# A change to a kernel

A Trainium2 kernel in raw Bass. Each change is traced through the code before it is run; then its result is given, and at the end why.

## The inputs

From the reference program:

~~~python
D_MODEL = 1024
BATCH = 1
SEQ = 128
DEPTH = 2
DEC_BATCH = 1
DEC_SEQ = 512
PAST_LEN = 128
GRID_W = 64
HEAD_DIM = 64
A_HEADS = 8
A_KV_HEADS = 2
WINDOW = 128
ATTN_BLOCK = 128
B_HEADS = 4
CONV_W = 5
GDN_CHUNK = 64
C_HEADS = 4
HGRN_CHUNK = 64
D_A = A_HEADS * HEAD_DIM
D_KV = A_KV_HEADS * HEAD_DIM
D_B = B_HEADS * HEAD_DIM
D_C = C_HEADS * HEAD_DIM
D_MIX = D_A + D_B + D_C
D_IN = (D_A + 2 * D_KV) + (4 * D_B + 4 * B_HEADS) + 5 * D_C
D_FF = 2816
N_EXPERTS = 8
TOP_K = 2
EXPERT_FF = 1024
ROPE_THETA = 10000.0
NORM_EPS = 1e-5
MASK_VALUE = -1e30
TINY = 1e-30
F32 = jnp.float32
kernel_name = 'hybrid_flow_backbone_step'
~~~

The reference program's inputs, by name, type and shape:

~~~text
x_prompt: float32 [1, 128, 1024]
x_sample: float32 [1, 512, 1024]
cache_k: float32 [1, 2, 128, 2, 64]
cache_v: float32 [1, 2, 128, 2, 64]
state_gdn: float32 [1, 2, 2, 4, 64, 64]
state_hgrn: float32 [1, 2, 2, 4, 64, 64]
c: float32 [1, 1024]
c_ctx: float32 [1024]
w_mod: float32 [2, 1024, 6144]
b_mod: float32 [2, 6144]
w_in: float32 [2, 1024, 3088]
conv_w: float32 [2, 5, 768]
attn_sink: float32 [2, 8]
gdn_a_log: float32 [2, 2, 4]
gdn_dt_bias: float32 [2, 2, 4]
gdn_norm_w: float32 [2, 64]
hgrn_lb: float32 [2, 2, 256]
hgrn_norm_w: float32 [2, 64]
w_out: float32 [2, 1024, 1024]
ln_g: float32 [2, 2, 1024]
ln_b: float32 [2, 2, 1024]
ffn_w1: float32 [1, 1024, 2816]
ffn_w3: float32 [1, 1024, 2816]
ffn_w2: float32 [1, 2816, 1024]
moe_router: float32 [1, 1024, 8]
moe_router_b: float32 [1, 8]
moe_w1: float32 [1, 8, 1024, 1024]
moe_w3: float32 [1, 8, 1024, 1024]
moe_w2: float32 [1, 8, 1024, 1024]
~~~

## The kernel

This version passes the check below. Parts that the changes do not touch are left out, as marked.

~~~python
from contextlib import ExitStack
import numpy as np
import concourse.bass as bass
from concourse import mybir
ALU = mybir.AluOpType
ACT = mybir.ActivationFunctionType
F32 = mybir.dt.float32
F16 = mybir.dt.float16
BF16 = mybir.dt.bfloat16
AX_X = mybir.AxisListType.X
P = 128
D = 1024
KT = D // P
LAT = 512
CTX = 128
NT = LAT + CTX
# ... lines 17 to 30 left out
SIDE = {5: ["l20"], 6: ["l21"], 7: ["l22"], 8: ["l23"], 16: ["gate"]}
SIDE.update({10 + t: [f"kv{t}"] for t in range(5)})
SLOTS = 4
MT = 17
MQ = 4
MS = MT * MQ
ALPHA = (2.0 * DEPTH) ** 0.25
ATT_SCALE = HD ** -0.5
# ... lines 39 to 46 stand in the diff
for _n, _w in _WIDTH:
    CONST_AT[_n] = (_at, _w)
    _at += _w
NCONST = _at
NRES = CONST_AT["cos"][0]
def constant_table():
    t = np.zeros((P, NCONST), np.float32)
    def put(name, a):
        o, w = CONST_AT[name]
        t[:, o:o + w] = np.asarray(a, np.float32).reshape(P, w)
    put("ident", np.eye(P))
    put("mean", np.full((P, 1), 1.0 / D))
    i = np.arange(P)
    put("blk", (i[:, None] // HD) == (i[None, :] // HD))
    rot = np.zeros((P, P))
    for m in range(P):
        if m % 32 < 16:
            rot[m + 16, m] = -1.0
        else:
            rot[m - 16, m] = 1.0
    put("rot", rot)
    inv = np.float32(10000.0) ** (-np.arange(16, dtype=np.float32) * np.float32(2.0) / np.float32(32))
    tok = np.arange(LAT)
    pos = np.where(((i % HD) // 32 == 0)[:, None], (tok // 64)[None, :], (tok % 64)[None, :]).astype(np.float32)
    ang = (pos * inv[i % 16][:, None]).astype(np.float32)
    put("cos", np.cos(ang))
    put("sin", np.sin(ang))
    a, b = i[:, None], i[None, :]
    hg = np.zeros((P, 8, P))
    mk = np.zeros((P, 8, P))
    for lev in range(LEV):
# ... lines 78 to 80 left out
        hg[:, lev] = np.where(right, (a > mid) & (a <= b), (a > b) & (a <= mid))
        mk[:, lev] = (a // (2 * s) == b // (2 * s)) & ((a % (2 * s)) < s) & right
    hg[:, 7] = a <= b
    mk[:, 7] = a == b
    put("hg", np.stack([hg, hg[::-1, :, ::-1]], 1))
    mk = np.stack([mk, mk[::-1, :, ::-1]], 1)[:, :, NEAR]
    pairs = mk.reshape(2, 64, 2, 6, 2, 64)
    pairs = np.concatenate([pairs[b_, :, :, :, b_] for b_ in range(2)]).transpose(0, 2, 1, 3)
    put("wide", pairs[:, 1:5] * np.array([-1.0, 1.0, 1.0, 1.0]).reshape(1, 4, 1, 1))
    put("first", np.concatenate([pairs[:, 0].reshape(P, P), pairs[:, 5, 0]], 1))
    mk = mk.reshape(4, 32, 2, 6, 4, 32)
    put("near", np.concatenate([mk[b_, :, :, :, b_] for b_ in range(4)]))
    put("rev", np.stack([a > b, a < b], 1))
    zero = np.zeros((P, P))
    before = np.where(b >= a, 0.0, -1e30)
    after = np.where(b <= a, 0.0, -1e30)
# ... lines 97 to 103 stand in the diff
    return 4 if n == 4 else (n if d == 0 else 3 - n)
def cv_col(c):
    return c * P + (2 if c == 4 else 0)
MOD_AT = {j: i for i, j in enumerate(("q3", "ka", "va", "f0b", "f1b", "b0", "b1", "b2", "b3", "b4", "b5", "gb0", "gb1", "ib",
                                     "ckt", "gc0"))}
TURN_AT = {"f1b": 0, "b3": 1, "gb1": 2, "qc0": 3}
MOD_FETCH = {"f0": (0,), "f1": (1, 2), "b0": (3,), "b1": (4, 5), "b2": (6, 7), "ba": (8, 9), "i": (10, 11), "gc": (12,),
               "qc": (13, 14, 15)}
TURN_UNIT = {3: 4, 6: 5, 9: 6, 13: 7, 16: 8, 19: 9}
def mod_pieces(x):
    return tuple(range(16 + 6 * x // 5, 16 + 6 * (x + 1) // 5))
def mod_piece(i):
    if i < 16:
        return 0, i + 8
    return 1, i - 16 + (4 if 32 <= i < 36 else -4 if i >= 36 else 0)
def mod_job(x):
    if x.startswith("*mp"):
        l, i = mod_piece(int(x[3:]))
        return f"{l}.mp{i}"
    l, i = mod_piece(4 * int(x[3:]))
    return f"{l}.mt{i // 4}"
def psum_plan():
    names = ["cT"] + [f"0.mp{i}" for i in range(4)] + ["par", "0.mt0"] + [f"0.mp{i}" for i in range(4, 8)] + ["0.mt1"]
    names += [f"xt{t}" for t in range(TT)]
    loops = {}
    for l in range(DEPTH):
        units = [f"{n}_{t}" for n in range(5) for t in range(4)]
        j = [f"q{t}" for t in range(4)] + ["ka", "va", "f0a", "f0b", "f1a", "f1b"] + [f"b{t}" for t in range(6)]
        j += ["gb0", "gb1", "ba", "ia", "ib", "kout", "ckt"] + [f"rot{t}" for t in range(5)]
        j += ["gc0", "gc1", "qc0"]
        if l == 0:
            j = [y for x in j for y in [x] + [f"*mt{TURN_AT[x]}" for _ in "1" if x in TURN_AT]
                 + [f"*mp{MOD_AT[x]}" for _ in "1" if x in MOD_AT]]
        j += ["S" + units[0], "S" + units[1], "qc1"]
        for x in range(len(units)):
            if x + 2 < len(units):
                j.append("S" + units[x + 2])
            j.append("T" + units[x])
            if l == 0:
                j += ["*mp" + str(i) for i in mod_pieces(x)]
            if x:
                j.append("O" + units[x - 1])
            if l == 0 and x in TURN_UNIT:
                j.append("*mt" + str(TURN_UNIT[x]))
                j += ["g2r"] * (x == 16)
            j += SIDE.get(x, [])
        j.append("O" + units[-1])
# ... lines 151 to 174 left out
        while sum(":" not in (x or "") for x in names) % SLOTS:
            names.append(None)
# ... lines 177 to 194 left out
def weight_plan():
    names, loops = [], {}
    for l in range(DEPTH):
        j = ["qa0", "qa1", "kv", "f0", "f1", "b0", "b1", "b2", "gb", "ba", "i", "gc", "qc"]
        for x in j:
            names.append(f"{l}.{x}")
            if l == 0 and x in MOD_FETCH:
                names += ["%d.mod%d" % mod_piece(i) for i in MOD_FETCH[x]]
        if l == 0:
            for i in range(16, 40):
                names.append("%d.mod%d" % mod_piece(i))
# ... lines 206 to 208 left out
        while len(names) % 3:
            names.append(None)
# ... lines 211 to 213 left out
    for n, name in enumerate(names):
# ... lines 215 to 222 left out
        if "mod" not in name:
            if not name.endswith("ffn"):
                split[name] = len(order)
            order.append(name)
    return plan, base, [n for n in names if n], split, split_base
def release(l, what):
    if what.startswith("wo"):
        return f"{l}.wo{2 * int(what[2]) + 1}"
    return f"{l}." + {"qa0": "q1", "qa1": "q3", "kv": "va", "b0": "b1", "b1": "b3", "b2": "b5",
                      "gb": "gb1", "ba": "ba", "f0": "f0b", "f1": "f1b", "i": "ib", "qc": "qc1", "gc": "gc1"}[what]
def backbone_kernel(nc, x_prompt, x_sample, cache_k, cache_v, state_gdn, state_hgrn, c, c_ctx, w_mod, b_mod, w_in,
                    conv_w, attn_sink, gdn_a_log, gdn_dt_bias, gdn_norm_w, hgrn_lb, hgrn_norm_w, w_out, ln_g, ln_b,
                    ffn_w1, ffn_w3, ffn_w2, moe_router, moe_router_b, moe_w1, moe_w3, moe_w2, table,
# ... lines 236 to 245 left out
    with ctx:
        where = [(nc.sbuf_base + 31) // 32 * 32]
        def sb(name, shape):
            t = nc.alloc_sbuf_tensor_at(name, shape, F32, offset=where[0])
            ADDR[name] = where[0]
            where[0] += (int(np.prod(shape[1:])) * 4 + 31) // 32 * 32
# ... lines 252 to 265 left out
        va = sb("va", [P, TT, P])
# ... lines 267 to 274 left out
        par = sb("par", [P, 3 * P])
# ... lines 276 to 283 left out
        modrow = sb("modrow", [P, 1024])
# ... lines 285 to 296 left out
        HG = ADDR["const"] + 4 * CONST_AT["hg"][0]
# ... lines 298 to 300 left out
        yb = [over("yb0", [P, D], ADDR["modrow"]), over("yb1", [P, D], SPARE)]
        sgate = over("sgate", [P, 2, 256], SPARE + 4096)
        aT = over("aT", [P, 3, 512], ADDR["va"], F16)
        aval = over("aval", [P, 2, 256], ADDR["va"] + 3072)
# ... lines 305 to 311 left out
        hot = over("hot", [P, TT, P], ADDR["const"] + 4 * (CONST_AT["blk"][0] + 6), F16)
        iota = over("iota", [P, P], ADDR["const"] + 4 * (CONST_AT["blk"][0] + 6 + TT * P // 2))
# ... lines 314 to 317 left out
        def mem(t, at, *shape):
            v = t[:, at:at + int(np.prod(shape))]
            if len(shape) == 2:
                return v.rearrange("p (a b) -> p a b", a=shape[0])
            if len(shape) == 3:
                return v.rearrange("p (a b c) -> p a b c", a=shape[0], b=shape[1])
            return v
        def cst(name, *shape):
            o, w = CONST_AT[name]
            return mem(const, o, *(shape + (w // int(np.prod(shape)),)))
        def parts(v, *shape):
            h = v.bitcast(F16)
            n = int(np.prod(shape))
# ... lines 331 to 334 left out
        lnm = [mem(const, CONST_AT["hg"][0] + 32 * i, 2, KT, 2) for i in range(3)]
        lnr = mem(const, CONST_AT["hg"][0] + 96, 3, 2, KT)
        ident, blk, rot, am, tie = (cst(n) for n in ("ident", "blk", "rot", "am", "tie"))
# ... lines 338 to 340 left out
        mean = cst("mean").broadcast_to([P, P])
        hg, rev = cst("hg", 2, 8), cst("rev", 2)
        inc = hg[:, :, 7]
# ... lines 344 to 364 left out
        FFN_AT = PADN + CVN + 6 * NT + TT * 768 - 3 * 2048
        SPLIT_FFN = [mem(mix, FFN_AT + 2048 * i, 2048) for i in range(3)]
        cosT, sinT = mem(arena, 4096, LAT), mem(arena, 4096 + LAT, LAT)
        spare = mem(const, CONST_AT["room"][0], CONST_AT["room"][1])
        MOD0 = [mem(mix, 0, KT, 1024)[:, :, 256 * i:256 * i + 256] for i in range(4)]
        MOD0 += [mem(hTf, 0, KT, 512)[:, :, 256 * i:256 * i + 256] for i in range(2)]
        MOD0 += [mem(arena, KT * NT, KT, 256), mem(const, CONST_AT["hg"][0], KT, 256)]
# ... lines 372 to 377 stand in the diff
        a_s = [mem(arena, 1024 * i, 2, 512) for i in (0, 1, 4)]
        a_pT = [mem(arena, 2048 + 1024 * i, 2, 512) for i in range(2)]
        lf2 = mem(extra, 0, TT * 512)
        sqb = mem(mix, 0, 4, CVW)
        rsb = [mem(mix, 4 * CVW + CVW * i, CVW) for i in range(2)]
        vaf = va[:, :, :].rearrange("p t n -> p (t n)")
        osq, osqL, osqC = mem(spare, 0, 2, NT), mem(mix, 2048, 2, NT)[:, :, 0:LAT], mem(mix, 3328, 2, P)
        ors, orsL, orsC = mem(spare, 1280, NT), [mem(spare, 1280, LAT), vaf[:, 0:LAT]], mem(spare, 1792, 2, P)
        oat = [mem(spare, 1024 + P * i, P) for i in range(4)]
        oa2 = parts(hTf[:, 0:4 * NT], 4, NT)
        og2, oh2 = ([v.bitcast(F16).rearrange("p (t n) -> p t n", t=2)[:, :, i * NT:(i + 1) * NT] for i in range(2)]
                    for v in (spare[:, 0:2 * NT], mix[:, 2048:2048 + 2 * NT]))
# ... lines 390 to 408 left out
        Tt64 = [mem(spare, 512 * i, 8, 64) for i in range(2)]
        Wc = [mem(spare, 1024 + 512 * i, 8, 64) for i in range(2)]
# ... lines 411 to 423 left out
        hg16 = modrow[:, :].bitcast(F16).rearrange("p (d v i) -> p d v i", d=2, v=8)
# ... lines 425 to 466 left out
        class Lane:
# ... lines 468 to 477 left out
            def full(self, job):
                slot, turn = PS[job]
                self.eng.wait_ge(ps_full[slot], turn + 1)
                return ps[:, slot]
            def free(self, ins, job):
                slot, turn = PS[job]
                ins.then_inc(ps_free[slot], 1)
                self.eng.wait_ge(ps_free[slot], turn + 1)
            def done(self, job):
                slot, turn = PS[job]
                self.eng.wait_ge(ps_free[slot], turn + 1)
        def wpiece(slot, n=256):
            return wbuf[:, slot, 0:8 * n].rearrange("p (k n) -> p k n", k=KT)
        IN_PIECES = ["qa0", "qa1", "kv", "f0", "f1", "b0", "b1", "b2", "gb", "i", "gc", "qc"]
# ... lines 492 to 524 left out
        groups = ((0, 0, LAT), (1, LAT, NT))
        PIECES = ((0, slice(0, 128)), (0, slice(128, 320)), (0, slice(320, LAT)), (1, slice(LAT, NT)))
        def norm_of(l, i):
            return (i - 1 if l == 0 else 2), (24, 32, l) if i == 1 else (0, 8, l + 1)
        def window(n):
            if n == 4:
                return None, 0, P, LAT, None, ()
# ... lines 532 to 536 left out
        def _(sp):
            HEAD, HG0, HG1 = CONST_AT["blk"][0], CONST_AT["hg"][0], CONST_AT["room"][0]
            def constants(a, b, to):
                sp.dma_start(const[:, a:b], table[:, a:b]).then_inc(sg[to], 16)
# ... lines 541 to 548 left out
            def freed(slot):
# ... lines 550 to 554 left out
                elif what.startswith("mod"):
                    bank, turn = PS[f"{l}.mp{what[3:]}"]
# ... lines 557 to 559 left out
            def fetch(name):
# ... lines 561 to 581 left out
                else:
                    off = {"kv": OFF_KV, "b0": OFF_B, "b1": OFF_B + 256, "b2": OFF_B + 512, "gb": OFF_GB, "f0": OFF_F,
# ... lines 584 to 592 left out
            blank = table[:, CONST_AT["zero"][0]:CONST_AT["zero"][0] + D]
# ... lines 594 to 675 left out
        def _(pool):
# ... lines 677 to 686 left out
            for l in range(DEPTH):
# ... lines 688 to 692 left out
                pool.dma_start(mem(arena, 4096, 2 * LAT), table[:, NRES:NRES + 2 * LAT]).then_inc(sg["rope_in"], 16)
# ... lines 694 to 703 left out
                pool.dma_start(new_v[0, l].rearrange("t g d -> t (g d)"), va[:, 4, :]).then_inc(sg["out_done"], 16)
# ... lines 705 to 807 left out
                L.do(g.tensor_tensor(osqL, hT[:, 6:8, 0:LAT], hT[:, 6:8, 0:LAT], ALU.mult), "o_sq")
# ... lines 809 to 862 left out
        def _(act):
            L = Lane(act, "act_chain")
            a = nc.scalar
            def copy(dst, src, job=None, scale=1.0):
                ins = a.activation(dst, src, ACT.Copy, scale=scale)
                L.free(ins, job) if job else L.do(ins)
# ... lines 869 to 871 left out
                act.wait_ge(w_full[slot], 64 * (turn + 1))
                L.do(a.activation(wpiece(slot, n), wpiece(slot, n), ACT.Copy, scale=WS))
                if before:
                    L.full(release(l, before))
                L.do(a.activation(split_parts(what)[0], wpiece(slot, n), ACT.Copy), "w_hi")
            def tokens_in(t):
                copy(xT[:, :, t * P:(t + 1) * P], L.full(f"xt{t}").rearrange("p (k i) -> p k i", k=KT), f"xt{t}")
# ... lines 879 to 890 stand in the diff
                      (rows[0:32, 1, :], ln_g.rearrange("l i (k p) -> (l i k) p", p=P)),
                      (rows[32:64, 1, :], ln_b.rearrange("l i (k p) -> (l i k) p", p=P)),
                      (rows[64:124, 1, :], conv_w.rearrange("l w (t p) -> (l w t) p", p=P))]
            par_in += [(rows[2 * i:2 * i + 2, 2, f * HD:(f + 1) * HD], w)
                       for i, w in enumerate((gdn_norm_w, hgrn_norm_w)) for f in range(2)]
            par_in += [(sink[:, :], attn_sink.rearrange("l h -> (l h)").partition_broadcast(P)),
                       (alog[:, :], gdn_a_log.rearrange("l d h -> (l d h)").partition_broadcast(P)),
                       (dtb[:, :], gdn_dt_bias.rearrange("l d h -> (l d h)").partition_broadcast(P)),
# ... lines 899 to 918 stand in the diff
                    tokens_in(t + 1)
                upper_h(t)
            upper(0, "qa1")
            for l in range(DEPTH):
                J = lambda name: f"{l}.{name}"
                if l:
                    act.wait_ge(sg["out_done"], OUTS * l)
                for t in range(4):
                    if t == 2:
# ... lines 928 to 939 stand in the diff
                    L.do(a.activation(wr2[0], wr[:, :, :], ACT.Copy), "wr_hi")
                    L.do(a.activation(lbrow, lbrow, ACT.Exp))
                    L.do(a.activation(alog[:, :], alog[:, :], ACT.Exp), "lb_exp")
                for h in range(2):
                    for part, t0, t1 in (("a", 0, 4), ("b", 4, 5)):
                        j = J(f"f{h}{part}")
# ... lines 946 to 952 stand in the diff
                    L.do(a.activation(pad[:, t, 2:2 + LAT], s[:, 0:LAT], ACT.Copy, scale=IWS))
                    ins = a.activation(pad[:, t, 4 + LAT:4 + NT], s[:, LAT:NT], ACT.Copy, scale=IWS)
                    L.free(ins, J(f"b{t}"))
                    if t % 2:
# ... lines 957 to 979 stand in the diff
                copy(qc[:, 0, :], L.full(J("qc0"))[:, 0:NT], J("qc0"), IWS)
                def exps(x):
                    n, t = units[x]
                    w = window(n)[2]
                    sm = small[:, x % 3]
                    L.need("sm_in")
                    j, S = J(f"S{n}_{t}"), a_s[x % 3]
                    s = L.full(j).rearrange("p (f w) -> p f w", f=2) if l else S
                    for f in range(2):
                        ins = a.activation(S[:, f, 0:w], s[:, f, 0:w], ACT.Exp, bias=sm[:, 2 + f:3 + f],
                                           scale=ATT_SCALE if l else 1.0, accum_out=sm[:, 4 + f:5 + f])
                        L.free(ins, j) if l and f else L.do(ins)
                    L.do(a.activation(sm[:, 6:8], sm[:, 6:8], ACT.Exp), "sm_exp")
                def output(x):
# ... lines 994 to 997 left out
                    copy(oat[x % 4], L.full(j)[:, 0:P], j)
                def side(x):
# ... lines 1000 to 1008 left out
                    if 5 <= x < 9:
# ... lines 1010 to 1013 left out
                        L.free(a.activation(rsb[t % 2], L.full(j)[:, 0:CVW], ACT.Ln, bias=eps[:, 1:2]), j)
# ... lines 1015 to 1017 left out
                    if 10 <= x < 15:
                        j = J(f"kv{x - 10}")
                        copy(ktok[:, x - 10, :], L.full(j)[:, 0:256])
                        copy(vtok[:, x - 10, :], L.full(j)[:, 256:512], j)
                    if x == 18:
                        L.done(J("gate"))
                        L.do(a.activation(EGL, EGL, ACT.Exp), "egl_ready")
                exps(0)
                exps(1)
                copy(qc[:, 1, :], L.full(J("qc1"))[:, 0:NT], J("qc1"), IWS)
                for x, (n, t) in enumerate(units):
# ... lines 1029 to 1037 stand in the diff
                        output(x - 1)
                    if l == 0 and x + 2 < len(units):
                        exps(x + 2)
                    side(x)
                    if l == 0 and x == 16:
                        copy(g2row[0:2, :], L.full("0.g2r")[0:2, :], "0.g2r")
                        for i in range(2):
                            act.dma_start(g2_rows[i:i + 1, :], g2row[i:i + 1, :]).then_inc(sg["g2_out"], 16)
# ... lines 1046 to 1050 left out
                act.dma_start(near.rearrange("p d v i -> p (d v i)"),
                              table[:, CONST_AT["near"][0]:CONST_AT["wide"][0]]).then_inc(sg["near_in"], 16)
                act.dma_start(mem(wflat, 4608, 512), table[:, CONST_AT["wide"][0]:CONST_AT["first"][0]]).then_inc(sg["near_in"], 16)
                act.dma_start(mem(mix, 2 * TT * 256 + 512, 192), table[:, CONST_AT["first"][0]:NCONST]).then_inc(sg["near_in"], 16)
# ... lines 1055 to 1075 left out
                def negate(dst, j, m, sign=-1.0):
                    s = L.full(j)[:, 0:m * dst.shape[2]].rearrange("p (m i) -> p m i", m=m)
                    L.free(a.activation(dst, s, ACT.Copy, scale=sign), j)
                def inverse(n, v):
                    j = J(f"t{n}_{v}")
                    L.free(a.activation(T64[n % 2], L.full(j)[:, 512:1024].rearrange("p (m i) -> p m i", m=8), ACT.Copy), j)
# ... lines 1082 to 1090 left out
                def new_values(n):
# ... lines 1092 to 1094 left out
                    L.free(a.activation(vnew, L.full(j)[:, 0:512], ACT.Copy), j)
# ... lines 1096 to 1106 left out
                def keys(n):
# ... lines 1108 to 1110 left out
                    copy(KTt[n % 2], s[:, 0:512].rearrange("p (m i) -> p m i", m=4))
                    L.free(a.activation(RV, s[:, 512:1024].rearrange("p (m i) -> p m i", m=2), ACT.Exp), J(f"hk{n}"))
                def decays(u):
# ... lines 1114 to 1124 left out
                    L.free(a.activation(Eb[u % 3], L.full(j).rearrange("p (m i) -> p m i", m=8), ACT.Exp), j)
# ... lines 1126 to 1128 left out
                for i in range(7):
# ... lines 1130 to 1164 left out
                    if (l, i) == (0, 4):
                        L.do(a.activation(hg16[:, :, 0:7], hg[:, :, 0:7], ACT.Copy))
                        L.do(a.activation(rev16, rev, ACT.Copy), "hg_ready")
# ... lines 1168 to 1186 left out
                def roots(r, s, j=None):
                    ins = a.activation(r, s, ACT.Ln, scale=1.0 / HD, bias=eps[:, 0:1])
                    L.free(ins, j) if j else L.do(ins)
# ... lines 1190 to 1217 left out
                roots(orsL[0], s[:, 0:LAT])
                roots(orsL[1], s[:, LAT:2 * LAT], J("rsL"))
                for t in range(2):
                    L.need("o_ready")
                    L.do(a.activation(oh2[0][:, t, 0:LAT], hT[:, 6 + t, 0:LAT], ACT.Copy), "om_hi")
# ... lines 1223 to 1226 left out
                L.do(a.activation(osqC, hT[:, 6:8, LAT:NT], ACT.Square), "oc_sq")
                roots(orsC, L.full(J("rsC"))[:, 0:2 * P].rearrange("p (t i) -> p t i", t=2), J("rsC"))
                L.need("o_ready")
                L.do(a.activation(oh2[0][:, :, LAT:NT], hT[:, 6:8, LAT:NT], ACT.Copy), "om_hi")
                for what in OUT_PIECES[2:]:
                    upper(l, what)
                def norm(i):
                    z, r = nbuf[l % 2], mrstd[:, :] if l % 2 else rstd
                    at, _ = norm_of(l, i)
                    def root(v):
                        j, c = J(f"var{i}{'abcd'[v]}"), PIECES[v][1]
                        L.free(a.activation(r[:, c], L.full(j)[:, 0:c.stop - c.start], ACT.Ln, bias=eps[:, 0:1]), j)
# ... lines 1239 to 1246 left out
                    def square(v):
                        c = PIECES[v][1]
                        L.done(J(f"mean{i}")) if v == 3 else L.need("centred")
# ... lines 1250 to 1261 left out
                if l % 2:
                    L.do(a.activation(id16[:, :], ident, ACT.Copy), "id_ready")
# ... lines 1264 to 1297 left out
            def rows_h(t):
                copy(htok[:, t, :].bitcast(F16), L.full(f"1.ht{t}").bitcast(F16), f"1.ht{t}")
            def rows_x(t):
                if t == 4:
                    act.wait_ge(sg["x1_first"], 16)
                copy(x1tok[:, t % 4, :], L.full(f"1.xk{t}"), f"1.xk{t}")
# ... lines 1304 to 1381 left out
        def route(L, v_, tt, ts, stt, residual, J):
# ... lines 1383 to 1392 left out
            tt(geq, geq, tie.rearrange("p (a b) -> p a b", a=NE).unsqueeze(1).broadcast_to([P, TT, NE, NE]), ALU.mult)
# ... lines 1394 to 1399 left out
            t128, one = cst("tile"), cst("tile")[:, 1:2]
# ... lines 1401 to 1414 left out
            tt(c8, tie.rearrange("p (a b) -> p a b", a=NE), tiles.unsqueeze(1).broadcast_to([P, NE, NE]), ALU.mult)
# ... lines 1416 to 1438 left out
        def _(dve):
            L = Lane(dve, "dve_chain")
            v_ = nc.vector
            def tt(o, x, y, op, to=None, job=None):
                ins = v_.tensor_tensor(o, x, y, op)
                L.free(ins, job) if job else L.do(ins, to)
            def ts(o, x, s1, op0, s2=None, op1=ALU.bypass, to=None, job=None):
                ins = v_.tensor_scalar(o, x, s1, s2, op0, op1)
                L.free(ins, job) if job else L.do(ins, to)
            def stt(o, x, s, y, op0, op1, to=None, job=None):
                ins = v_.scalar_tensor_tensor(out=o, in0=x, scalar=s, in1=y, op0=op0, op1=op1)
                L.free(ins, job) if job else L.do(ins, to)
            L.do(v_.memset(eps[:, 0:1], 1e-5))
            L.do(v_.memset(eps[:, 1:2], 1e-6))
            L.do(v_.memset(siluc[:, 16:48], 0.0), "pad_cols")
            dve.wait_ge(sg["tab_in"], 16 * (1 + PAR_DMAS))
            dve.wait_ge(sg["c_in"], 48)
            L.do(v_.tensor_copy(identb, ident))
            L.do(v_.tensor_copy(edges, am.rearrange("p (e i) -> p e i", e=5)[:, 1:4:2]))
            tt(lbt[:, :], lbrow[:, 0], lbrow[:, 1], ALU.max)
            tt(lbrow[:, 0], lbrow[:, 0], lbt[:, :], ALU.subtract)
            tt(lbrow[:, 1], lbrow[:, 1], lbt[:, :], ALU.subtract, to="lb_in")
            L.done("par")
            def modulate(l, shift, scale):
                def scaled(t):
                    L.done(f"xt{t}")
                    g = t // 4
                    for k in range(KT):
                        ts(zmod[t % 2][:, k], xT[:, k, t * P:(t + 1) * P], modT[:, l, scale + k, g:g + 1], ALU.mult,
                           modT[:, l, shift + k, g:g + 1], ALU.add, to="scaled" if k == KT - 1 else None)
                def lower(t):
                    c = slice(t * P, (t + 1) * P)
                    L.need("hi_ready")
# ... lines 1472 to 1478 left out
            def norm_rows(l, i):
                n, (shift, scale, ml) = norm_of(l, i)
                at = P + (l * 2 + i - 1) * KT
                g, b = par[:, at:at + KT], par[:, 32 + at:32 + at + KT]
# ... lines 1483 to 1488 left out
            def norm(l, i):
                n, _ = norm_of(l, i)
                z, r = nbuf[l % 2], mrstd[:, :] if l % 2 else rstd
                j = f"{l}.mean{i}"
# ... lines 1493 to 1527 left out
            def mod_chunk(l, c):
                j = f"{l}.mt{c}"
                M = modT[:, l, 8 * c:8 * c + 8, :]
                s = L.full(j)[:, 0:16].rearrange("p (t g) -> p t g", g=2)
                b = par[:, 48 * l + 8 * c:48 * l + 8 * c + 8].unsqueeze(2).broadcast_to([P, 8, 2])
                tt(M, s, b, ALU.add, job=j)
                if c % 3 == 1:
                    ts(M, M, 1.0, ALU.add, to=None)
                if c % 3 == 2:
                    ts(M, M, IWS, ALU.mult)
# ... lines 1538 to 1556 stand in the diff
                else:
                    ts(lfd, lfd, 1.0, ALU.add)
                    L.do(v_.reciprocal(lfd, lfd))
                    lbb = lbt[:, :].unsqueeze(1).broadcast_to([P, TT, 512])
                    tmp = lf2.rearrange("p (t n) -> p t n", t=TT)
                    tt(tmp, lf, lbb, ALU.mult)
                    tt(lf, lf, tmp, ALU.subtract)
                    tt(lf, lf, lbb, ALU.add)
                    ts(lf2, lfd, 1e-30, ALU.max, 2.0 ** -60, ALU.min)
# ... lines 1566 to 1576 stand in the diff
                        at = P + 64 + (l * CONV + w) * 6 + t
                        if w == 0:
                            ts(cv[:, t, :], pad[:, t, 0:CVW], par[:, at:at + 1], ALU.mult)
                        else:
                            stt(cv[:, t, :], pad[:, t, w:w + CVW], par[:, at:at + 1], cv[:, t, :], ALU.mult, ALU.add,
                                to="conv_done" if (t, w) == (5, CONV - 1) else None)
                zb = ba[:, :, 0:8].rearrange("p t (d h) -> p d t h", d=2)
                za = ba[:, :, 8:16].rearrange("p t (d h) -> p d t h", d=2)
                def by_head(v):
                    return v[:, l * 8:l * 8 + 8].rearrange("p (d h) -> p d h", d=2).unsqueeze(2).broadcast_to([P, 2, TT, 4])
                def by_tile(v):
                    return v.rearrange("p d (t h) -> p d t h", t=TT)
                L.do(v_.tensor_copy(by_tile(LNB), zb))
# ... lines 1590 to 1595 stand in the diff
                    tt(rtmp, s[:, 0:LAT], sinT, ALU.mult, job=J(f"rot{t}"))
# ... lines 1597 to 1602 stand in the diff
                    _, _, w, _, m0, _ = window(n)
                    sm, S = small[:, x % 3], a_s[x % 3][:, :, 0:w]
                    j = J(f"S{n}_{t}")
                    s = L.full(j).rearrange("p (f w) -> p f w", f=2)[:, :, 0:w]
                    snk = sink[:, l * 8 + t:l * 8 + t + 5:4]
                    if l:
                        L.do(v_.tensor_reduce(sm[:, 0:2], s, AX_X, ALU.max))
                        stt(sm[:, 0:2], sm[:, 0:2], ATT_SCALE, snk, ALU.mult, ALU.max)
                    else:
                        if n == 4:
                            ts(S, s, ATT_SCALE, ALU.mult, job=j)
                        else:
                            stt(S, s, ATT_SCALE, am[:, m0:m0 + w].unsqueeze(1).broadcast_to([P, 2, w]), ALU.mult, ALU.add, job=j)
# ... lines 1616 to 1649 left out
                        tt(GC, s[:, :, 0], LNB, ALU.subtract)
                        tt(EGL, s[:, :, 1], LNB, ALU.add, job=J("gate"))
                scores(0)
                scores(1)
                divide(0)
                for x in range(len(units)):
                    if x + 2 < len(units):
# ... lines 1657 to 1664 stand in the diff
                        cc = chunk(d, n) * P
                        tt(hT[:, tile:tile + 2, cc:cc + P], hT[:, tile:tile + 2, cc:cc + P],
                           slot[:, d * 256:d * 256 + 256].rearrange("p (r i) -> p r i", r=2), ALU.add,
                           to="oc_ready" if (n, d, tile) == (4, 1, 6) else None)
                    if n == 3:
                        L.free(v_.memset(S, 0.0), job)
                        return
# ... lines 1672 to 1675 left out
                def differences(n):
# ... lines 1677 to 1680 left out
                    for d in range(2):
                        w = am[:, (1 + 2 * d) * P:(2 + 2 * d) * P].unsqueeze(1).broadcast_to([P, 4, P])
# ... lines 1683 to 1720 left out
                def blocks32(n):
# ... lines 1722 to 1726 left out
                    L.free(v_.tensor_copy(T64[n % 2][32:64, 0:4, 0:32], s[32:64, 16:20]), j)
                def blocks64(n):
                    j = J(f"t{n}_6")
                    s = L.full(j)[:, 0:256].rearrange("p (m i) -> p m i", m=4)
                    L.free(v_.tensor_copy(LT[n % 3][0:64, 0:4, 64:128], s[0:64]), j)
# ... lines 1732 to 1786 left out
                def gated(o, r, gate, t):
                    L.need("rs_ready")
                    at = 2 * P + (t // 2) * 2 + l
                    stt(o, o, par[:, at:at + 1], r, ALU.mult, ALU.mult)
# ... lines 1791 to 1818 left out
                lat, last = slice(0, LAT), slice(LAT, NT)
# ... lines 1820 to 1951 left out
        def _(pe):
# ... lines 1953 to 1965 left out
            def mm(o, w, x, first=True, last=True):
                return mm_(o, w, x, start=first, stop=last, skip_group_check=True)
            def wide(s, w, x, first, last):
                mm(s[:, 0:LAT], w, x[:, 0:LAT], first, last)
                return mm(s[:, LAT:NT], w, x[:, LAT:NT], first, last)
# ... lines 1971 to 1983 left out
            def by_pieces(s, w, pieces):
                for c in pieces:
                    L.need("h_ready")
                    ins = []
                    for t in range(2):
# ... lines 1989 to 1992 left out
                        ins.append(last)
                return ins
            def mod_piece_job(l, i):
# ... lines 1996 to 1998 left out
                else:
                    w = piece(f"{l}.mod{i}")
                s = open_(f"{l}.mp{i}")
                for k in range(KT):
                    q = 32 * (k % 4)
                    ins = mm(s[q:q + 32, 0:256], siluc[:, 2 * k:2 * k + 32], w[:, k], k < 4, k >= 4)
                close(ins, f"{l}.mp{i}")
# ... lines 2006 to 2018 stand in the diff
            close(tr_(s[:, 0:16], crows[0:16, :], ident[0:16, 0:16]), "cT")
            L.done("cT")
            L.need("pad_cols")
            for i in range(4):
                mod_piece_job(0, i)
            pe.wait_ge(sg["tab_in"], 16 * (1 + PAR_DMAS))
            s = open_("par")
            for k, n in enumerate((96, 124, 4)):
                ins = tr_(s[:, k * P:k * P + n], rows[0:n, k, :], ident[0:n, 0:n])
            close(ins, "par")
# ... lines 2029 to 2032 left out
            for t in range(TT):
                pe.wait_ge(st_full[t], 16)
                s = open_(f"xt{t}")
                for k in range(KT):
                    ins = tr_(s[:, k * P:(k + 1) * P], xin[:, t, k * P:(k + 1) * P], ident)
                close(ins, f"xt{t}")
            for l in range(DEPTH):
# ... lines 2040 to 2045 left out
                def mods_at(job):
                    if l:
                        return
                    if job in TURN_AT:
                        lm, i = mod_piece(4 * TURN_AT[job])
                        mod_turn(lm, i // 4)
                    if job in MOD_AT:
                        mod_piece_job(*mod_piece(MOD_AT[job]))
                for t in range(2, 4):
                    project(l, "qa1", J(f"q{t}"), (t % 2) * P, h2)
                mods_at("q3")
                project(l, "kv", J("ka"), 0, h2)
                mods_at("ka")
# ... lines 2059 to 2069 left out
                tokens(J("va"), w, (P, 256), range(TT))
                mods_at("va")
# ... lines 2072 to 2079 left out
                for t in range(2):
                    project(l, "gb", J(f"gb{t}"), t * P, h2)
                    mods_at(f"gb{t}")
# ... lines 2083 to 2085 left out
                tokens(J("ib"), w, (0, 256), range(4, 5))
                mods_at("ib")
                L.done(J("ka"))
                s = open_(J("kout"))
                close(tr_(s[:, 0:P], qk[:, 4, LAT:NT], ident), J("kout"))
                pe.wait_ge(sg["cache_in"], 32 * (l + 1))
                s = open_(J("ckt"))
                close(tr_(s[:, 0:P], cachek[:, :], ident), J("ckt"))
                mods_at("ckt")
                for t in range(5):
                    s = open_(J(f"rot{t}"))
                    close(mm(s[:, 0:LAT], rot, qk[:, t, 0:LAT]), J(f"rot{t}"))
# ... lines 2098 to 2103 left out
                L.done(J("ckt"))
                L.done(J("va"))
# ... lines 2106 to 2120 left out
                def output(x):
# ... lines 2122 to 2125 left out
                    for b in range(w // P):
                        for f in range(2):
                            if cache_at is not None and b * P == cache_at:
                                vals = cachev[:, f * HD:(f + 1) * HD]
                            else:
                                vals = va[:, (tok + b * P - band_at) // P, f * HD:(f + 1) * HD]
# ... lines 2132 to 2134 left out
                def side(x):
                    if x == 5:
                        L.need("l2_sq")
                    if 5 <= x < 9:
                        s = open_(J(f"l2{x - 5}"))
                        mm(s[:, 0:512], blk, sqb[:, x - 5, 0:512])
                        close(mm(s[:, 512:CVW], blk, sqb[:, x - 5, 512:CVW]), J(f"l2{x - 5}"))
                    if x == 10:
                        L.need("l2_ready", 4)
                    if 10 <= x < 15:
                        s = open_(J(f"kv{x - 10}"))
                        cc = cv_col(x - 10)
                        for i in range(4):
                            ins = tr_(s[:, i * P:(i + 1) * P], cv[:, 2 + i, cc:cc + P], ident)
                        close(ins, J(f"kv{x - 10}"))
                    if x == 16:
# ... lines 2151 to 2153 left out
                        for d in range(2):
                            mm(s[:, d * 40:d * 40 + 20], inc[:, d], LA[:, d])
                            ins = mm(s[:, d * 40 + 20:d * 40 + 40], rev[:, d], LA[:, d])
# ... lines 2157 to 2160 left out
                for x, (n, t) in enumerate(units):
# ... lines 2162 to 2166 left out
                    for f in range(2):
                        for b in range(w // P):
                            ins = tr_(s[:, f * 512 + b * P:f * 512 + (b + 1) * P], a_s[x % 3][:, f, b * P:(b + 1) * P], ident)
                    close(ins, J(f"T{n}_{t}"))
                    if l == 0:
                        for i in mod_pieces(x):
                            mod_piece_job(*mod_piece(i))
                    if x:
                        output(x - 1)
                    if l == 0 and x in TURN_UNIT:
                        lm, i = mod_piece(4 * TURN_UNIT[x])
# ... lines 2178 to 2329 left out
                def keys(n):
# ... lines 2331 to 2334 left out
                    for x in range(4):
                        tr_(s[:, x * P:(x + 1) * P], KK[n % 2][:, x // 2, (x % 2) * P:(x % 2 + 1) * P], ident)
# ... lines 2337 to 2425 left out
                for u in range(UNITS):
# ... lines 2427 to 2454 left out
                    if u in (1, 2):
# ... lines 2456 to 2458 left out
                        close(wide(s, blk, osq[:, u - 1], True, True), J(f"rs{u - 1}"))
# ... lines 2460 to 2463 left out
                for t in range(2):
                    ins = mm(s[:, t * LAT:(t + 1) * LAT], blk, osqL[:, t])
                close(ins, J("rsL"))
                lat, last = [slice(0, LAT)], [slice(LAT, NT)]
# ... lines 2468 to 2486 left out
                close(mm(s[:, 0:2 * P], blk, osqC.rearrange("p t i -> p (t i)")), J("rsC"))
# ... lines 2488 to 2492 left out
                def average(i, k):
# ... lines 2494 to 2497 left out
                    s = ps[:, PS[J(f"mean{i}")][0]]
                    return wide(s, mean, xT[:, k], k == 0, k == KT - 1)
                def variance(i):
                    z = nbuf[l % 2]
                    for v, (_, c) in enumerate(PIECES):
# ... lines 2503 to 2505 left out
                        for k in range(KT):
                            ins = mm(s[:, 0:c.stop - c.start], mean, z[:, k, c], k == 0, k == KT - 1)
# ... lines 2508 to 2567 left out
            def to_rows_x(t):
                s = open_(f"1.xk{t}")
                for k in range(KT):
                    ins = tr_(s[:, k * P:(k + 1) * P], xT[:, k, t * P:(t + 1) * P], ident)
# ... lines 2572 to 2601 left out
            mm(s[:, 0:40], rev[:, 1], picked)
            mm(s[:, 40:80], mean, picked)
            close(mm(s[:, 80:80 + P], mean, rev[:, 1]), "1.rank")
# ... lines 2605 to 2664 left out
                                     (q, t, a_ + b_) == (0, 0, 0), (q, t, a_) == (MQ - 1, 1, 1))
                ins.then_inc(sg["m_down"], 1)
            for s in range(MS + 2):
                if s < MS:
                    up(s)
                if 0 <= s - 2:
                    down(s - 2)
                if 0 <= s - 1 < MS:
# ... lines 2673 to 2679 stand in the diff
_OUTS = [(1, CTX, D), (1, LAT, D), (1, DEPTH, CTX, 2, HD), (1, DEPTH, CTX, 2, HD), (1, DEPTH, 2, 4, HD, HD),
         (1, DEPTH, 2, 4, HD, HD)]
def kernel(**inputs):
    import concourse.bacc as bacc
    from concourse.bass_utils import run_bass_kernel_spmd
    nc = bacc.Bacc("TRN2", target_bir_lowering=False, num_devices=1)
    arrays, args = {}, []
    for name in _INS + ["table"]:
        a = np.ascontiguousarray(constant_table() if name == "table" else inputs[name])
        arrays[f"in_{name}"] = a
        args.append(nc.dram_tensor(f"in_{name}", a.shape, mybir.dt.from_np(a.dtype), kind="ExternalInput").ap())
    for i, shape in enumerate(_OUTS):
        args.append(nc.dram_tensor(f"out_{i}", shape, F32, kind="ExternalOutput").ap())
# ... lines 2693 to 2695 left out
~~~

## The check

Each version is built for the chip and then run in the instruction-level simulator with its race detector on. The run must end, and the outputs must be finite and agree with the reference within bounds. A version can fail by a data race, a semaphore race, a deadlock, NaN or inf, wrong values, a read of memory that it has not written, or a refusal by the build. The simulator fills memory that was never written with NaN and refuses most reads of bytes that still belong to an earlier tile. The race detector takes semaphore waits and drains, with what follows from them, as order. Queue order serves between TensorE's matmuls and transposes, except in the row-tile case below; on another engine it does not order a compute instruction's write after an earlier compute instruction's read, whatever the distance. It also counts as data races, when nothing orders them, two engines on one PSUM bank and 32-partition quadrant, reads included; two matmuls from different row tiles of one tiling mode into one bank and quadrant; and two Pool instructions in which different Q7 cores both read or both write the same 16 partitions, the cores being counted from each operand's start partition. A wait on an engine's compute instruction covers its earlier compute instructions. Most reads of SBUF or PSUM bytes last written under another tensor's name are refused, padding included.

## Change 1, to the kernel above

~~~diff
--- before.py
+++ after.py
@@ -39,8 +39,8 @@
 WS = 1024.0
 IWS = 1.0 / WS
 OFF_BA, OFF_F, OFF_I, OFF_QC, OFF_GC, OFF_GB, OFF_B, OFF_KV = 1792, 1808, 2320, 2576, 2832, 1536, 768, 512
-_WIDTH = [("ident", P), ("sel", 2), ("blk", P), ("rot", P), ("rev", 2 * P), ("am", 5 * P), ("tie", 64), ("mean", 1), ("tile", 17),
-          ("gap", 4), ("hg", 2 * 8 * P), ("room", 2 * 8 * P), ("cos", LAT), ("sin", LAT),
+_WIDTH = [("ident", P), ("skip", 2), ("blk", P), ("rot", P), ("rev", 2 * P), ("am", 5 * P), ("tie", 64), ("mean", 1), ("tile", 17),
+          ("gap", 4), ("hg", 2 * 8 * P), ("room", 2 * 8 * P), ("cos", LAT), ("sin", LAT), ("sel", 32),
           ("zero", D), ("near", 2 * 6 * 32), ("wide", 4 * 2 * 64), ("first", 3 * 64)]
 CONST_AT = {}
 _at = 0
@@ -97,7 +97,7 @@
     put("am", np.stack([zero, before, zero, after, zero], 1))
     e = np.arange(8)
     put("tie", np.broadcast_to((e[None, :] < e[:, None]).reshape(1, 64), (P, 64)))
-    put("sel", np.stack([i % 32 == g for g in range(2)], 1))
+    put("sel", np.stack([i % 32 == g for g in range(32)], 1))
     put("tile", np.broadcast_to(np.arange(MT).reshape(1, MT), (P, MT)))
     return t
 def chunk(d, n):
@@ -372,6 +372,7 @@
         zmod = [mem(arena, KT * NT + D * i, KT, P) for i in range(2)]
         crows = mem(extra, 2048, P)
         rtmp, siluc, g2row = mem(spare, 1024, LAT), mem(spare, 1536, 48), mem(extra, 0, D)
+        sel = mem(spare, 1600, 32)
         yacc = mem(arena, 0, KT, NT)
         xin = mem(arena, 0, TT, D)
         qk = mem(arena, KT * NT, 5, NT)
@@ -879,12 +880,6 @@
             def upper_h(t):
                 L.need("scaled")
                 L.do(a.activation(h2[0][:, :, t * P:(t + 1) * P], zmod[t % 2], ACT.Copy), "hi_ready")
-            def mod_row(l, i):
-                j = f"{l}.mp{i}"
-                copy(modrow[:, (i % 4) * 256:(i % 4 + 1) * 256], L.full(j)[:, 0:256], j)
-            def early_row(l, job):
-                if l == 0:
-                    mod_row(*mod_piece(MOD_AT[job]))
             act.dma_start(crows[0:8, :], c[0].rearrange("(k p) -> k p", p=P)).then_inc(sg["c_in"], 16)
             act.dma_start(crows[8:16, :], c_ctx.rearrange("(k p) -> k p", p=P)).then_inc(sg["c_in"], 16)
             par_in = [(rows[0:96, 0, :], b_mod.rearrange("l (t p) -> (l t) p", p=P)),
@@ -899,20 +894,18 @@
                        (lbrow.rearrange("p l n -> p (l n)"), hgrn_lb.rearrange("l d n -> (l d n)").partition_broadcast(P)),
                        (brr[:, :], moe_router_b[0].partition_broadcast(P)),
                        (wr[:, :, :], moe_router[0].rearrange("(k p) e -> p k e", p=P))]
+            o, n = CONST_AT["sel"]
+            par_in.append((sel, table[:, o:o + n]))
             assert len(par_in) == PAR_DMAS
             for o, i in par_in:
                 act.dma_start(o, i).then_inc(sg["tab_in"], 16)
             L.free(a.activation(siluc[:, 0:16].rearrange("p (k g) -> p g k", g=2),
                                 L.full("cT")[:, 0:16].rearrange("p (g k) -> p g k", g=2), ACT.Silu), "cT")
-            for i in range(4):
-                mod_row(0, i)
             s = L.full("par")
             copy(par[:, 0:96], s[:, 0:96])
             copy(par[:, P:P + 124], s[:, P:P + 124])
             copy(par[:, 2 * P:2 * P + 4], s[:, 2 * P:2 * P + 4], "par")
             upper(0, "qa0")
-            for i in range(4, 8):
-                mod_row(0, i)
             tokens_in(0)
             for t in range(TT):
                 if t + 1 < TT:
@@ -928,12 +921,9 @@
                         upper(l, "kv")
                     copy(qk[:, t, :], L.full(J(f"q{t}"))[:, 0:NT], J(f"q{t}"), IWS)
                 upper(l, "f0")
-                early_row(l, "q3")
                 copy(qk[:, 4, :], L.full(J("ka"))[:, 0:NT], J("ka"), IWS)
-                early_row(l, "ka")
                 copy(va[:, :, :], L.full(J("va"))[:, 0:NT].rearrange("p (t n) -> p t n", t=TT), J("va"), IWS)
                 upper(l, "f1")
-                early_row(l, "va")
                 if l == 0:
                     L.need("lb_in")
                     L.do(a.activation(wr[:, :, :], wr[:, :, :], ACT.Copy, scale=WS))
@@ -946,7 +936,6 @@
                         s = L.full(j)[:, 0:(t1 - t0) * 256].rearrange("p (t n) -> p t n", n=256)
                         L.free(a.activation(lf[:, t0:t1, h * 256:(h + 1) * 256], s, ACT.Exp, scale=-IWS), j)
                     upper(l, ("b0", "b1")[h])
-                    early_row(l, f"f{h}b")
                 L.need("pad_zero")
                 for t in range(6):
                     s = L.full(J(f"b{t}"))
@@ -957,23 +946,17 @@
                         upper(l, ("b2", "gb", "i")[t // 2])
                     if t == 3:
                         upper(l, "ba")
-                    early_row(l, f"b{t}")
                 for t in range(2):
                     L.free(a.activation(gbc[:, t, :], L.full(J(f"gb{t}"))[:, 0:NT], ACT.Silu, scale=IWS), J(f"gb{t}"))
-                    early_row(l, f"gb{t}")
                 upper(l, "gc")
                 for part, t0, t1 in (("a", 0, 4), ("b", 4, 5)):
                     j = J(f"i{part}")
                     copy(iv[:, t0:t1, :], L.full(j)[:, 0:(t1 - t0) * 256].rearrange("p (t n) -> p t n", n=256), j, IWS)
                 upper(l, "qc")
-                early_row(l, "ib")
                 copy(koutb[:, :], L.full(J("kout"))[:, 0:P], J("kout"))
                 copy(cachekT[:, :], L.full(J("ckt"))[:, 0:P], J("ckt"))
-                early_row(l, "ckt")
                 for t in range(2):
                     L.free(a.activation(gbc[:, 2 + t, :], L.full(J(f"gc{t}"))[:, 0:NT], ACT.Silu, scale=IWS), J(f"gc{t}"))
-                    if t == 0:
-                        early_row(l, "gc0")
                 L.need("conv_done")
                 L.do(a.activation(cv, cv, ACT.Silu), "conv_silu")
                 act.preload_act_table_set("natural_log_exp_and_others")
@@ -1029,9 +1012,6 @@
                     w = window(n)[2]
                     j = J(f"T{n}_{t}")
                     copy(a_pT[x % 2][:, :, 0:w], L.full(j).rearrange("p (f w) -> p f w", f=2)[:, :, 0:w], j)
-                    if l == 0:
-                        for i in mod_pieces(x):
-                            mod_row(*mod_piece(i))
                     if l and x + 2 < len(units):
                         exps(x + 2)
                     if x:
@@ -1538,19 +1518,32 @@
             def chunk_of(k):
                 lm, i = mod_piece(4 * k)
                 mod_chunk(lm, i // 4)
-            mod_chunk(0, 0)
-            mod_chunk(0, 1)
+            def mod_row(l, i):
+                j = f"{l}.mp{i}"
+                L.free(v_.transpose(modrow[:, (i % 4) * 256:(i % 4 + 1) * 256], L.full(j)[:, 0:256]), j)
+            def row_of(job):
+                mod_row(*mod_piece(MOD_AT[job]))
+            for c in range(2):
+                for i in range(4):
+                    mod_row(0, 4 * c + i)
+                mod_chunk(0, c)
             for l in range(DEPTH):
                 J = lambda name: f"{l}.{name}"
                 if l == 0:
                     modulate(l, 0, 8)
+                    for job in ("q3", "ka", "va"):
+                        row_of(job)
                 if l == 0:
                     L.need("lb_exp")
                     tt(lbrow[:, 0], lbrow[:, 0], lbrow[:, 1], ALU.add)
                     L.do(v_.reciprocal(lbt[:, :], lbrow[:, 0]))
                     tt(lbt[:, :], lbt[:, :], lbrow[:, 1], ALU.mult)
+                if l == 0:
+                    row_of("f0b")
                 L.done(J("f1b"))
                 if l == 0:
+                    chunk_of(TURN_AT["f1b"])
+                    row_of("f1b")
                     ts(lfd, lfd, 1.0, ALU.add, 1e30, ALU.min)
                     ts(lf2, lfd, 2.0 ** -60, ALU.mult, 1.0, ALU.max)
                     ts(lfd, lfd, 2.0 ** 60, ALU.min, to="f_in")
@@ -1566,11 +1559,15 @@
                     ts(lf2, lf2, 2.0 ** 60, ALU.mult)
                     ts(lfd, lfd, 2.0 ** -60, ALU.max, to="f_in")
                 for t in range(6):
-                    if l == 0 and t in (0, 4):
-                        chunk_of(TURN_AT["f1b" if t == 0 else "b3"])
+                    if l == 0:
+                        if t == 3:
+                            chunk_of(TURN_AT["b3"])
+                        row_of(f"b{t}")
                     L.done(J(f"b{t}"))
                     if l == 0 and t == 5:
+                        row_of("gb0")
                         chunk_of(TURN_AT["gb1"])
+                        row_of("gb1")
                     if t == 5:
                         ts(ba[:, :, :], L.full(J("ba"))[:, 0:80].rearrange("p (t n) -> p t n", t=TT), IWS, ALU.mult, job=J("ba"))
                     for w in range(CONV):
@@ -1590,6 +1587,9 @@
                 stt(SB, LNB, -1.0, LNB, ALU.mult, ALU.max)
                 tt(by_tile(ZA), za, by_head(dtb), ALU.add)
                 stt(SP, ZA, -1.0, ZA, ALU.mult, ALU.max, to="ab_in")
+                if l == 0:
+                    row_of("ib")
+                    row_of("ckt")
                 dve.wait_ge(sg["rope_in"], 16 * (l + 1))
                 for t in range(5):
                     s = L.full(J(f"rot{t}"))
@@ -1597,6 +1597,7 @@
                     tt(qk[:, t, 0:LAT], qk[:, t, 0:LAT], cosT, ALU.mult)
                     tt(qk[:, t, 0:LAT], qk[:, t, 0:LAT], rtmp, ALU.add, to="rope_ready")
                 if l == 0:
+                    row_of("gc0")
                     chunk_of(TURN_AT["qc0"])
                 def scores(x):
                     n, t = units[x]
@@ -1657,8 +1658,11 @@
                         scores(x + 2)
                     if x + 1 < len(units):
                         divide(x + 1)
-                    if l == 0 and x in TURN_UNIT:
-                        chunk_of(TURN_UNIT[x])
+                    if l == 0:
+                        for i in mod_pieces(x):
+                            mod_row(*mod_piece(i))
+                        if x in TURN_UNIT:
+                            chunk_of(TURN_UNIT[x])
                     side(x)
                 def update(S, slot, weight, job, n, tile):
                     for d in range(2):
@@ -2006,13 +2010,14 @@
             def mod_turn(l, c):
                 s = open_(f"{l}.mt{c}")
                 L.done(f"{l}.mp{4 * c + 3}")
-                for k in range(KT):
-                    ins = mm(s[:, 2 * k:2 * k + 2], modrow[:, k * P:(k + 1) * P], cst("sel"))
+                part = modrow.rearrange("p (k a i) -> p a k i", a=4, i=32)
+                for q in range(4):
+                    ins = mm(s[32 * q:32 * q + 32, 0:16], sel, part[:, q, :, 0:2])
                 close(ins, f"{l}.mt{c}")
             def gate_rows():
                 s = open_("0.g2r")
-                for h in range(2):
-                    ins = mm(s[0:2, h * 512:h * 512 + 512], cst("sel"), modrow[:, h * 512:h * 512 + 512])
+                for k in range(32):
+                    ins = mm(s[0:2, k * 32:k * 32 + 32], modrow[:, k * 32:k * 32 + 2], sel)
                 close(ins, "0.g2r")
             pe.wait_ge(sg["c_in"], 48)
             s = open_("cT")
@@ -2673,7 +2678,7 @@
                     turn_a(s - 1)
                 if s % MQ == 2 and s // MQ + 1 < MT:
                     gathered(s // MQ + 1)
-PAR_DMAS = 14
+PAR_DMAS = 15
 _INS = ["x_prompt", "x_sample", "cache_k", "cache_v", "state_gdn", "state_hgrn", "c", "c_ctx", "w_mod", "b_mod", "w_in",
         "conv_w", "attn_sink", "gdn_a_log", "gdn_dt_bias", "gdn_norm_w", "hgrn_lb", "hgrn_norm_w", "w_out", "ln_g", "ln_b",
         "ffn_w1", "ffn_w3", "ffn_w2", "moe_router", "moe_router_b", "moe_w1", "moe_w3", "moe_w2"]
~~~

### Trace

1. The hunks, in order.
   - Table: the old two-column "sel" place becomes "skip"; a 32-column "sel" goes in after "sin".
   - `put("sel", …)` now builds 32 columns.
   - `sel = mem(spare, 1600, 32)` is a new view in the room area.
   - ACT loses `mod_row` and `early_row`, and every call of them.
   - ACT's parameter list gains one DMA, table to `sel`, on `tab_in`.
   - DVE gains `mod_row` as `v_.transpose` from a PSUM slot into `modrow`. It is called at start-up, through the projections, in the convolution loop, after the rotary part and in the units loop.
   - PE's `mod_turn` and `gate_rows` read the new layout with `sel`.
   - `PAR_DMAS` goes from 14 to 15.

2. Table layout. "skip" keeps the two columns, so blk, hg, room, cos and sin keep their offsets. The later entries are taken by name, and the last by `NCONST`. Pool's load `NRES:NRES+2 * LAT` still ends at "sin". `put` reshapes to (128, 32), which matches `np.stack` of 32 vectors of length 128. This closes.

3. Does `sel` collide in the room area? It takes columns 1600 to 1632. `siluc` takes 1536 to 1584, `rtmp` 1024 to 1536 and `oat` 1024 to 1536. `ors` (1280 to 1920) and `Wc` (1024 to 2048) belong to later phases. `MOD0`'s last entry takes 2048 columns from hg, which end where room begins. Some lines that may use room are left out. On the printed ones there is no clash.

4. Is `sel` loaded before use? `assert len(par_in) == PAR_DMAS` holds with 15, and PE does `pe.wait_ge(sg["tab_in"], 16 * (1 + PAR_DMAS))`, now 256, before "par". `mt0` is planned after that. Closed by that wait.

5. Is the new arithmetic right? The Trainium skill's VectorE page says the DVE transpose works on independent 32x32 blocks. With partition 32a+i and column 32B+c, `modrow` then holds row c of partial a at output n = 32B+i.
   - `part[:, q, :, 0:2]` takes blocks B = 4k+q, columns g = 0, 1.
   - `sel[p, m]` is one where p % 32 == m. The product at partition 32q+m, column 2k+g therefore sums the four partials at n = 128k+32q+m. That is the layout `mod_chunk` reads as "(t g)".
   - `gate_rows` gives row g, column 32k+i, summed over the four partials.
   
   The values agree. All 128 partitions of the source are written, since `siluc[:, 2 * k:2 * k + 32]` reaches column 46 of 48 and the pads are cleared.

6. Start-up on PE, run by hand. The plan begins "cT", "0.mp0" to "0.mp3", "par", "0.mt0", "0.mp4" and so on. PE's code has the same order: `close(…, "cT")`, then `for i in range(4): mod_piece_job(0, i)`, then `s = open_("par")`. `SLOTS = 4`. The assignment lines are left out, but the padding `% SLOTS` and the (slot, turn) pairs show rotation: cT slot 0 turn 0, mp0 slot 1 turn 0, mp1 slot 2 turn 0, mp2 slot 3 turn 0, mp3 slot 0 turn 1, par slot 1 turn 1.

7. Who empties those slots? cT is freed by ACT's Silu, `L.free(…, "cT")`, so mp3 can open. mp0 to mp3 were freed by the removed ACT loop `for i in range(4): mod_row(0, i)`, which stood before `s = L.full("par")`. Their only consumer now is DVE's `mod_row`, through `L.free(v_.transpose(…), j)`.

8. Where does DVE reach that loop? Before it DVE runs the memsets, the waits on `tab_in` and `c_in`, two copies and the lbrow subtractions, then the unchanged line `L.done("par")`. The loop `for c in range(2): for i in range(4): mod_row(0, 4 * c + i)` is below it, after definitions that issue nothing. `done` is `self.eng.wait_ge(ps_free[slot], turn + 1)`: with slot 1 turn 1, DVE waits for `ps_free[1]` >= 2.

9. Can that count arrive? The first increment of `ps_free[1]` must come from the transpose of mp0, which DVE issues only after the wait. The second comes from ACT's last `par` copy, which follows `L.full("par")`. That needs PE to have written par, and PE's `open_("par")` needs slot 1 emptied of mp0. So DVE waits on ACT, ACT on PE, PE on DVE.

10. Could another slot assignment or a longer lead save it? The body of `open_` is not printed, so test it by count. With four slots and cT already freed, mp0 to mp3 occupy all four, none emptied. Par needs a fifth, whatever the mapping. Each slot is 1024 fp32 columns wide (`s[:, 512:1024]` is read), two of the eight banks in the skill's PSUM page, so four slots fill PSUM. Were `open_` not to wait, par would overwrite an unread mp0, but the (slot, turn) scheme exists to prevent that. The cycle stands.

11. Other places, briefly.
   - Modrow reuse: mt0 precedes mp4 in the plan, so a transpose that waits for mp4 follows the reads of mt0.
   - Projection order on DVE: q3, ka, va, f0b, mt for f1b, f1b, b0 to b2, mt for b3, b3, b4, b5, gb0, mt for gb1, gb1, ba, ib, ckt, rot, gc0, mt for qc0. This matches PE's order.
   - Units loop: pieces 16 to 19 finish at x = 3, where turn 4 follows; x = 19 ends at piece 39. `L.done(f"{l}.mp{4 * c + 3}")` covers earlier transposes, all on DVE.
   - The later write of `hg16` over `modrow` by ACT follows waits on later PE jobs, and PE itself waited for the transposes.

12. Weighing. The ring of steps 8 and 9 is met at start-up on every schedule, before any layer work. The layout and data paths show no fault. The forecast is a deadlock: DVE at `L.done("par")`, PE at `open_("par")`, ACT at `L.full("par")`.

Verdict before the run: it deadlocks (chance of passing: 4 in 100).

### Result

The version deadlocked.

~~~text
DeadlockException: Deadlock detected!
simulate(): machine quiescent with 15 timeline(s) still parked — deadlock:
  Core 0: ACT waits for PE, PE waits for ACT.
  The program has branches, so an instruction said to be still to come may never run.
  Core 0: ACT is stuck at I-3536 (Activation, kernel.py:868): ps_full1 (Sem104) is 1 and must be >= 2. PE I-12146 (Matmult, kernel.py:2032) would add 1, but comes 2 instructions after I-12144, where PE is stuck; 162 more instructions would add to it.
  Core 0: PE is stuck at I-12144 (Matmult, kernel.py:2032): ps_free1 (Sem108) is 0 and must be >= 1. ACT I-3540 (Activation, kernel.py:868) would add 1, but comes 2 instructions after I-3536, where ACT is stuck; 160 more instructio
~~~

## Trying a fix

Steps 7 to 9 found it: PE waits for `ps_free1` >= 1, ACT for `ps_full1` >= 2. The cut message does not show DVE, held at `L.done("par")`. That wait must follow the transpose of mp0 and precede `mod_chunk`, which reads `par`.

~~~diff
--- before.py
+++ after.py
@@ -1439,5 +1439,4 @@
             tt(lbrow[:, 0], lbrow[:, 0], lbt[:, :], ALU.subtract)
             tt(lbrow[:, 1], lbrow[:, 1], lbt[:, :], ALU.subtract, to="lb_in")
-            L.done("par")
             def modulate(l, shift, scale):
                 def scaled(t):
@@ -1527,4 +1526,6 @@
                 for i in range(4):
                     mod_row(0, 4 * c + i)
+                if c == 0:
+                    L.done("par")
                 mod_chunk(0, c)
             for l in range(DEPTH):
~~~

The transposes of mp0 to mp3 do not need `par`, so PE can open "par" and ACT can copy it; DVE still waits before its first printed read of `par`. Later rows and turns follow PE's order on the printed lines. The remaining risk is a fault hidden until now: another use of columns 1600 to 1632 of the room area, or a wait in left-out lines. A pass is likelier than not. Chance of passing: 77 in 100.

The patched version passed the check.

The run confirms that start-up passes the three-way wait and that the later order and layout hold in the simulator; the patched version was not run on a chip. The patch cures the fault: the first four transposes come before the wait, and `mod_chunk` stays behind it. It gives up no part of the change. The two hunks were not run apart.

## Why change 1 failed

The rule comes from the code: an engine must not wait for a later turn of a slot before it issues the instruction that empties the earlier turn. Before the change ACT's removed loop `for i in range(4): mod_row(0, i)` stood before `s = L.full("par")`, so DVE's early `L.done("par")` was harmless. A chip would hang too: the Trainium skill's page on debugging hangs lists an unsatisfiable set of semaphore waits as a cause (not run).

The trace in hindsight. Steps 8 and 9 decided it, and they hold. The message bears out the slot 1 turn 1 that step 6 inferred without the assignment lines, which are left out. The body of `open_` in step 10 was not printed; the message, with PE stuck on `ps_free1`, settles that it waits. Recounted: 16 * (1 + 15) = 256; `sel` ends at 1632; piece 39 falls at x = 19. The pass of the patched version bears out, in the simulator, the layout of step 5 and the later order of step 11. The trace named no second fault, and the run showed none.

To carry over. When the emptying of a rotating PSUM slot moves to another engine, check that no wait of that engine placed before the emptying needs a later turn of the same slots.
